# A change to a kernel

A Trainium2 kernel in raw Bass. Each change is traced through the code before it is run; then its result is given, and at the end why.

## The inputs

From the reference program:

~~~python
D_MODEL = 1024
BATCH = 1
SEQ = 512
DEPTH = 1
CTX_LEN = 256
GRID_W = 64
CHUNK = 128
ROWS_PER_CHUNK = CHUNK // GRID_W
EPS = 1e-6
SSD_HEAD_DIM = 64
SSD_HEADS = D_MODEL // SSD_HEAD_DIM
SSD_WIDTH = SSD_HEADS * SSD_HEAD_DIM
SSD_GROUPS = 4
SSD_STATE = 128
SSD_CONV = 3
DT_MIN = 0.001
DT_MAX = 0.1
GN = SSD_GROUPS * SSD_STATE
N_XBC = SSD_WIDTH + 2 * GN
N_SCAN = N_XBC + 2 * SSD_HEADS
MLP_WIDTH = D_MODEL
MLP_GROUP_DIM = 128
MLP_GROUPS = MLP_WIDTH // MLP_GROUP_DIM
N_IN = N_SCAN + SSD_WIDTH + 2 * MLP_WIDTH + 2 * D_MODEL
N_EXPERTS = 16
EXPERT_FF = D_MODEL
CAPACITY_FACTOR = 2
_first_inputs = first_inputs
_narrow_inputs = first_inputs
DEPTH_2 = 2
NA_HEADS = 8
NA_HEAD_DIM = 64
NA_WIDTH = NA_HEADS * NA_HEAD_DIM
NA_WIN_ROWS = 8
NA_WIN_COLS = 16
NA_COL_BLOCK = NA_WIN_COLS
NA_KEY_COL_BLOCK = 2 * NA_WIN_COLS
DIFF_HEADS = 4
DIFF_HEAD_DIM = 64
DIFF_QK_WIDTH = DIFF_HEADS * 2 * DIFF_HEAD_DIM
DIFF_V_WIDTH = DIFF_HEADS * 2 * DIFF_HEAD_DIM
MLA_HEADS = 8
def setup_inputs(seed=0):
    out = dict(first_inputs(seed))
    for name, value in second_inputs(seed + 1).items():
        if name != "x":
            out[name + "_2"] = value
    return out
def setup_inputs(seed=0):
    import zlib
    import numpy as np
    out = dict(_drawn_inputs(seed))
    spreads = {}
    factors = {'d_skip': 8.0,
     'b_gate_2': 8.0,
     'na_rpb_2': 25.328,
     'diff_lambda_2': 8.0,
     'diff_subln_g_2': 8.0,
     'mla_q_norm_g_2': 8.0,
     'mla_kv_norm_g_2': 8.0,
     'w_mla_qb_2': 4.893}
    for name, (base, spread) in spreads.items():
        noise = np.random.default_rng([zlib.crc32(name.encode()), seed]).standard_normal(out[name].shape)
        drawn = base * np.exp(spread * noise) if base else spread * noise
        out[name] = __import__('jax').numpy.asarray(drawn.astype(out[name].dtype))
    for name, factor in factors.items():
        out[name] = (out[name] * factor).astype(out[name].dtype)
    return out
~~~

## The kernel

This version passes the check below. Parts that the changes do not touch are left out, as marked.

~~~python
from contextlib import ExitStack
import numpy as np
import concourse.bass as bass
from concourse import mybir
F32 = mybir.dt.float32
ALU = mybir.AluOpType
ACT = mybir.ActivationFunctionType
AX = mybir.AxisListType
P = 128
D = 1024
KD = D // P
T = 512
TT = T // P
# ... lines 14 to 17 left out
PIECE, PIECES, HALVES = 2304, 3, 2
BANKS = 8
NEG = -1.0e30
HEADS, HDIM, GROUPS, STATE = 16, 64, 4, 128
HPG = HEADS // GROUPS
XBC = D + 2 * GROUPS * STATE
NSCAN = XBC + 2 * HEADS
EPS = 1e-6
EXPERTS, CAP = 16, 64
LAYERS = 2
# ... lines 28 to 36 left out
NA_HEADS, DF_HEADS, MLA_HEADS = 8, 4, 8
# ... lines 38 to 40 left out
QRANK, KVRANK, ROPE_D = 384, 256, 32
NLATENT = QRANK + KVRANK + 4 * ROPE_D
UNIT_LAG = 2
# ... lines 44 to 50 left out
        self.base, self.pos = [0] * self.n, 0
# ... lines 52 to 55 left out
        ring = Ring(self.full[first:last], self.free[first:last], self.step, self.given)
        ring.base = (self.reached() if self.reps else self.base)[first:last]
        return ring
    def joined(self, *parts):
        self.base = [b for ring in parts for b in ring.reached()]
        self.pos, self.reps = 0, 0
    def begin(self, keys, reps=1):
# ... lines 63 to 66 left out
        for k, key in enumerate(keys):
# ... lines 68 to 73 left out
    def filled(self, eng, key, i=0):
        slot, before = self.use[key]
        eng.wait_ge(self.full[slot], i * (self.step * self.count[slot]) + self.step * (before + 1))
    def filled_too(self, eng, key, later, i=0):
        if self.use[key][0] != self.use[later][0]:
            self.filled(eng, key, i)
    def vacant(self, eng, key, i=0):
        slot, before = self.use[key]
        if before + self.given:
            eng.wait_ge(self.free[slot], i * self.count[slot] + before + self.given)
    def put(self, key):
        return self.full[self.use[key][0]]
    def done(self, key):
        return self.free[self.use[key][0]]
# ... lines 88 to 93 left out
    def filled(self, eng, key):
        eng.wait_ge(self.full[self.slot(key)], 16 * (self.no[key] // len(self.full) + 1))
    def vacant(self, eng, key):
        if self.no[key] >= len(self.full):
            eng.wait_ge(self.read, self.no[key] - len(self.full) + 1)
    def put(self, key):
        return self.full[self.slot(key)]
    def done(self, key):
        return self.read
TWINS = {}
def r32(ap):
    return bass.AP(tensor=TWINS[ap.tensor.name], offset=ap.offset, ap=[list(d) for d in ap.ap])
# ... lines 106 to 113 left out
        self.ring = self.sb("ring", [P, SLOTS, SLAB])
        self.slabs = Ring([self.sem(f"slab_full{i}") for i in range(SLOTS)],
                          [self.sem(f"slab_read{i}") for i in range(SLOTS)], 16)
        self.bank = [ctx.enter_context(nc.psum_tensor(f"bank{i}", [P, 512], F32)) for i in range(BANKS)]
        self.banks = Ring([self.sem(f"bank_full{i}") for i in range(BANKS)],
                          [self.sem(f"bank_read{i}") for i in range(BANKS)], 1)
        self.halves = Ring([self.sem(f"split_done{i}") for i in range(HALVES)],
                           [self.sem(f"split_read{i}") for i in range(HALVES)], 1)
        self.norm_sems = [self.sem("norm_" + n) for n in
                          ("summed", "centred", "squared", "square_read", "root", "scaled", "rounded", "ready")]
        self.vec = self.sb("vec", [P, NVEC])
# ... lines 125 to 133 left out
    def sem(self, name, ctx=None):
# ... lines 135 to 138 left out
    def c(self, name, rows=P):
        a, n = CON[name][:2]
        return self.con[0:rows, a:a + n]
    def ps(self, key):
        return self.bank[self.banks.slot(key)]
    def slab(self, key, k, n):
        return self.ring[:, self.slabs.slot(key), 0:k * n].rearrange("p (k n) -> p k n", k=k)
def load_slab(core, sp, key, src, i=0, at=0):
    _, k, n = src.shape
    core.slabs.vacant(sp, key, i)
    dst = core.ring[:, core.slabs.slot(key), at:at + k * n].rearrange("p (k n) -> p k n", k=k)
# ... lines 150 to 153 left out
        last = pe.matmul(out, lhs[k], rhs[k], start=k == 0, stop=k == n - 1)
# ... lines 155 to 157 left out
CPAD = 32
# ... lines 159 to 161 left out
        last = pe.matmul(out[rows, :], c[:, k, :], w[:, k, :], start=k < 4, stop=k >= 4)
# ... lines 163 to 168 left out
        last = pe.matmul(out[rows, :], c[:, 4 * half + k, :], w[:, k, :], start=half == 0, stop=half == 1)
# ... lines 170 to 172 left out
        last = pe.transpose(out[:, m * P:(m + 1) * P], rows[:, m * P:(m + 1) * P], core.c("ident"))
    return last
def fold_modulation(dve, core, s, ps):
    dst = core.mod[:, 4 * s:4 * s + 4, :]
    four = ps[:, :].rearrange("p (m j c) -> p m c j", m=4, j=4)[:, :, 0:2, :]
    return dve.tensor_reduce(dst, four, AX.X, ALU.add)
def front(core, ctx, a):
    core.stage = "front_"
    nc, I = core.nc, core.ins
    TA = T + CTX
    NM = XBC // P
    sem = lambda n: core.sem(n, ctx)
# ... lines 185 to 189 left out
    rstd = core.sb("rstd", [P, TA], ctx)
    scale1 = core.sb("scale1", [P, KD, 2], ctx)
    dtw = core.sb("dtw", [P, 6, CT + TT, 2 * HEADS], ctx)
    raw, mag, ex, one_ex, ln_ex, rest = (dtw[:, k] for k in range(6))
# ... lines 194 to 222 left out
    keys = ["sq_l", "sq_c", "rms_l", "rms_c", ("ada", 0)]
# ... lines 224 to 311 left out
            def three(out, w, xs, waits):
                for k in range(KD):
                    if waits is not None:
                        pe.wait_ge(a.split, SPLIT_NO[waits, k])
                    (wh, wl), (xh, xl) = (w[0][:, k, :], w[1][:, k, :]), xs[k]
                    for n, (x, y) in enumerate(((wh, xh), (wh, xl), (wl, xh))):
                        last = pe.matmul(out, r32(x), r32(y), start=k == n == 0, stop=k == KD - 1 and n == 2)
                        if to_tell and (k < KD - 1 or n < 2):
                            last.then_inc(to_tell.pop(0), 1)
                return last
# ... lines 322 to 353 left out
                act.activation(rstd[:, lo:hi], core.ps(name)[:, 0:hi - lo], ACT.Sqrt, bias=core.c("eps6"), scale=1.0 / 32)\
# ... lines 355 to 517 left out
    core.stage = "scan_"
    nc = core.nc
    sem = lambda n: core.sem(n, ctx)
# ... lines 521 to 549 left out
    keys = ["sums", ("curve", 0), ("curve", 1)] + [("cb", t) for t in range(TT)]
    first = outs[0]
# ... lines 552 to 828 left out
def mixer_source(core, key):
    I = core.ins
    n, s, h = key
    first = {"z": NSCAN, "u": NSCAN + D, "v": NSCAN + 2 * D, "ga": NSCAN + 3 * D, "gb": NSCAN + 4 * D}
    w, c0 = (I["w_in"], first[n]) if n in first else ({"pa": I["w_pa"], "pb": I["w_pb"], "wo": I["w_o"]}[n], 0)
    return w_tiles(w, 512 * h, 512, c0 + 512 * s, 512)
def mixer_raw(core, p):
    at = core.slabs.slot(MIXER_PIECES[p]) * MIXER_PIECE
    return core.ring[:, :, :].rearrange("p a b -> p (a b)")[:, at:at + MIXER_PIECE]
def mixer_hi(core, p):
    at = (SLOTS + core.halves.slot(MIXER_PIECES[p])) * MIXER_PIECE
# ... lines 840 to 845 left out
    key = MIXER_PIECES[p]
# ... lines 847 to 849 left out
    at = (SLOTS + HALVES) * MIXER_PIECE
# ... lines 851 to 857 left out
    key = MIXER_PIECES[p]
# ... lines 859 to 871 left out
    core.stage = "mixer_"
    nc, I = core.nc, core.ins
    sem = lambda n: core.sem(n, ctx)
# ... lines 875 to 878 left out
    gate = core.sb("gate", [P, 4, T], ctx)
# ... lines 880 to 885 left out
    mv = core.sb("mv", [P, TT, 2], ctx)
# ... lines 887 to 921 left out
    keys = []
# ... lines 923 to 945 left out
            def three(out, lhs, rhs, half):
                for k in range(4):
                    for step, (x, y) in enumerate(((lhs[k][0], rhs[k][0]), (lhs[k][0], rhs[k][1]), (lhs[k][1], rhs[k][0]))):
                        last = pe.matmul(out, r32(x), r32(y), start=half == 0 and k == step == 0,
                                         stop=half == 1 and k == 3 and step == 2)
                        if to_tell and (k < 3 or step < 2):
                            last.then_inc(to_tell.pop(0), 1)
                return last
# ... lines 954 to 1274 left out
    core.stage = "router_"
    nc, I = core.nc, core.ins
    sem = lambda n: core.sem(n, ctx)
    strips = square_sum(core)
    raw = core.sb("raw", [P, TT, EXPERTS + 1], ctx)
    rstd = core.sb("rstd", [P, TT], ctx)
# ... lines 1281 to 1397 left out
def experts(core, ctx, b):
    core.stage = "experts_"
    nc = core.nc
    sem = lambda n: core.sem(n, ctx)
# ... lines 1402 to 1413 left out
        sem(n) for n in ("xg_done", "act_half", "hid_done", "ht_done", "y_done", "pick_done", "gates_done", "rows_done"))
# ... lines 1415 to 1433 left out
    with nc.Block() as block:
# ... lines 1435 to 1491 left out
                    last = pe.transpose(mix_ps(("put", i))[:, t * P:(t + 1) * P], gates[:, t, :], core.c("ident"))
# ... lines 1493 to 1529 left out
        def _(act):
# ... lines 1531 to 1537 left out
            def gathered(i):
                for hh in (0, 1):
                    key = ("xg", i, hh)
                    mix_banks.filled(act, key)
                    for m in range(4 * hh, 4 * hh + 4):
                        last = act.activation(xg[:, m, :], every(mix_ps(key), m - 4 * hh), ACT.Identity,
                                              bias=core.mod[:, 3 * KD + m, 0:1], scale=b.scale2[:, m:m + 1])
# ... lines 1545 to 1558 left out
                act.activation(put_of(i), mix_ps(("put", i))[:, :], ACT.Identity, accum_out=gate_of(i))\
# ... lines 1560 to 1578 left out
        def _(dve):
# ... lines 1580 to 1585 left out
            def rest_of_y(i):
                for hh in (0, 1):
                    key, cols = ("d", i, hh), slice(512 * hh, 512 * hh + 512)
# ... lines 1589 to 1599 left out
            for i in range(PAIRS):
                for hh in (0, 1):
                    dve.wait_ge(act_half, ACT_HALF["silu"] + 4 * i + hh)
                    gu_banks.filled(dve, ("u", i, hh))
                    dst = hid[:, 512 * hh:512 * hh + 512]
# ... lines 1605 to 1625 left out
class Norm:
    def __init__(self, core, per, sq, rstd, warm, banks, spread, before=0):
        self.spread = spread
        self.core, self.per, self.sq, self.before = core, per, sq, before
        self.rstd, self.warm, self.banks = rstd, warm, banks
        self.deep, self.last_summand = sq.shape[1], core.x[:, KD - 1, :]
        self.summed, self.centred, self.squared, self.square_read, self.root, self.scaled, self.rounded, self.ready = core.norm_sems
        self.inverse = core.counted[10]
    def ps(self, key):
        return self.core.bank[self.banks.slot(key)]
    def at(self, i, n, k, each=KD):
        return i * (self.per * each) + (self.before + n) * each + k
    def quarters(self, pe, n, mean, sq, start, stop):
        for q in range(TT):
            last = pe.matmul(self.ps(("var", n))[CPAD * q:CPAD * q + CPAD, 0:P], mean[:, 0:CPAD], sq[:, q * P:(q + 1) * P],
                             start=start, stop=stop)
# ... lines 1642 to 1646 left out
        core, banks = self.core, self.banks
        banks.vacant(pe, ("mean", n), i)
        pe.wait_ge(self.summed, self.at(i, n, 1, 2))
        pe.matmul(self.ps(("mean", n))[:, :], core.c("mean_d"), self.rstd[:, :], start=True, stop=False)
        pe.wait_ge(self.summed, self.at(i, n, 2, 2))
        pe.matmul(self.ps(("mean", n))[:, :], core.c("mean_d"), self.last_summand, start=False, stop=True)\
# ... lines 1653 to 1661 left out
        for sem in told:
# ... lines 1663 to 1669 left out
            last = pe.matmul(self.ps(("rstd", n))[:, q * P:(q + 1) * P], self.spread[:, q * P:(q + 1) * P], self.rstd[:, 0:P],
                             start=True, stop=True)
# ... lines 1672 to 1680 left out
    def vector(self, dve, i, n, gain, shift, src=None, meanwhile=None, final=False):
        core, banks = self.core, self.banks
# ... lines 1683 to 1685 left out
            last = dve.tensor_tensor(src[:, k, :], src[:, k, :], self.ps(("mean", n))[:, :], ALU.subtract)
# ... lines 1687 to 1693 left out
        dve.wait_ge(self.root, self.at(i, n, 1, 1))
# ... lines 1695 to 1697 left out
        for k in range(KD):
            last = dve.scalar_tensor_tensor(out=core.x[:, k, :], in0=src[:, k, :], scalar=gain(k),
                                            in1=self.ps(("rstd", n))[:, :], op0=ALU.mult, op1=ALU.mult)
            if k == KD - 1:
                last.then_inc(banks.done(("rstd", n)), 1)
# ... lines 1703 to 1709 left out
    def rest(self, dve, i, n, k, shift):
        x = self.core.x[:, k, :]
        dve.wait_ge(self.rounded, self.at(i, n, k + 1))
        dve.scalar_tensor_tensor(out=r32(x), in0=x, scalar=shift(k), in1=r32(self.core.x_hi[k]),
                                 op0=ALU.add, op1=ALU.subtract).then_inc(self.ready, 1)
    def scalar(self, act, i, n, shift, src=None, eps="eps5", final=None):
        core, banks = self.core, self.banks
# ... lines 1717 to 1724 left out
        act.activation(self.rstd[:, 0:P], self.ps(("var", n))[:, 0:P], ACT.Sqrt, bias=core.c(eps))\
           .then_inc(banks.done(("var", n)), 1)
        act.drain().then_inc(self.root, 1)
        for k in range(KD):
            act.wait_ge(self.scaled, self.at(i, n, k + 1))
            x = core.x[:, k, :]
            if final is None:
                act.activation(r32(core.x_hi[k]), x, ACT.Identity, bias=shift(k)).then_inc(self.rounded, 1)
            else:
                act.activation(x, x, ACT.Identity, bias=shift(k)).then_inc(final, 1)
def layer_plan():
# ... lines 1736 to 1738 left out
    feats = lambda name, hh: [("feat", name, m) for m in (2 * hh, 2 * hh + 1)]
    toks = lambda name, hh: [("tok", name, t, hh) for t in range(TT)]
    def turned(hh):
        a, b = feats("dfq", hh), feats("dfk", hh)
# ... lines 1743 to 1750 stand in the diff
        return [(kind, b, m) for c in range(4) for kind in ("gate", "branch") for m in (2 * c, 2 * c + 1)]
    first, last = len(units) // 3, len(units) + UNIT_LAG + 1
    fills = [(0, first // 2 - 1, feats("naq", 1) + feats("nak", 1) + toks("nav", 1)),
             (first // 2 - 1, first - 1, turned(0)),
             (first - 1, first + first // 2 - 1, turned(1)),
             (first + first // 2 - 1, 2 * first, latent),
             (2 * first, 2 * first + 4, queries),
             (2 * first + 4, 2 * first + 5, [("turns", h) for h in range(DF_HEADS)]),
             (2 * first + 5, last, gated(0) + gated(1))]
# ... lines 1760 to 1787 left out
LATENT_ROOT = {"q": 10, "kv": 6}
LATENTS = {"kv": (0, 2), "q": (2, 3)}
# ... lines 1790 to 1793 left out
def layers(core, ctx, out):
    core.stage = "layers_"
    nc, I = core.nc, core.ins
    sem = lambda n: core.sem(n, ctx)
    con2 = core.sb("con2", [P, NCON2], ctx)
    c2 = lambda n: con2[:, CON2[n][0]:CON2[n][0] + CON2[n][1]]
    x, x_hi, banks = core.x, core.x_hi, core.banks
    slabs, halves = core.slabs.part(0, PIECES), core.halves.part(0, HALVES)
    lv = core.sb("lv", [P, NLAYER], ctx)
    vec = lambda n, k=0: lv[:, LAYER[n][0] + k:LAYER[n][0] + k + 1]
    work = core.sb("work", [P, WORK * T], ctx)
    work_tile = lambda n: work[:, n * T:(n + 1) * T]
    tile = lambda name, m: work_tile(TILES[name][m])
    raw_at = lambda i, key: slabs.slot((i, key)) * PIECE
    hi_at = lambda i, key: (PIECES + halves.slot((i, key))) * PIECE
    heads_out = core.sb("heads_out", [P, 3, 4, T], ctx)
# ... lines 1810 to 1818 left out
    norm = Norm(core, 2, p[:, 2:6, :], rot, warm, banks, c2("spread"), before=1)
# ... lines 1820 to 1837 left out
    LATENT = 5
# ... lines 1839 to 1845 left out
    keys = []
    for e in plan:
        if e[0] == "scores":
# ... lines 1849 to 1858 stand in the diff
    seen = lambda u: near(u[2]) if u[0] == "na" else (0, TT)
    W, L0, G0 = "w_in_2", 3072, 3072 + NLATENT
    source = {}
    for g, names in enumerate((("naq", "nak", "nav"), ("dfq", "dfk", "dfv"))):
        source |= {(n, hh): (W, 0, D, 512 * (3 * g + k) + 256 * hh, 256) for hh in (0, 1) for k, n in enumerate(names)}
    source |= {("lat", c): (W, 0, D, L0 + 256 * c, 256) for c in range(3)}
    source |= {("mla", 0): ("w_mla_2", 0, 3 * 768), ("mla", 1): ("w_mla_2", 3 * 768, 2 * D)}
    for b in range(3):
        for c in range(4):
            source[("gate", b, c)] = (W, 0, D, G0 + b * D + 256 * c, 256)
            source[("branch", b, c)] = ("w_branch_2", BR * b, BR, 256 * c, 256)
    source |= {("wo", c): ("w_out_2", 0, D, 256 * c, 256) for c in range(4)}
# ... lines 1871 to 1877 stand in the diff
    def quarter(i, f, k, n, at=None):
        base = (raw_at if at is None else at)(i, ("ffn", f))
        return flat[:, base:base + 2 * KD * P].rearrange("p (k n) -> p k n", k=KD)[:, 4 * k:4 * k + 4, P * n:P * n + P]
    def slabs_of(e):
        if e[0] == "tok":
# ... lines 1883 to 1888 stand in the diff
    for e in plan:
        for key in slabs_of(e):
            n = split_no[key]
# ... lines 1892 to 1898 stand in the diff
    flat = core.ring[:, :, :].rearrange("p a b -> p (a b)")
    def parts(i, key):
        _, _, rows, _, cols = source[key]
        k, out = rows // P, []
# ... lines 1903 to 1914 stand in the diff
    slab_round, heads_round, heads_split, merged_round, merged_split, hidden_round, hidden_split, x_out = (
        sem(n) for n in ("slab_round", "heads_round", "heads_split", "merged_round", "merged_split", "hidden_round",
                         "hidden_split", "x_out"))
    hidden = lambda f: work_tile(f)
    def hidden_hi(f):
        if f < SOON:
            return heads_out[:, f // 4, f % 4, :]
        n = f - SOON
        return p[:, n, :] if n < 6 else pt[:, (n - 6) // 2, n % 2, :] if n < 10 else work_tile(KF + n - 10)
# ... lines 1924 to 1933 left out
    heads_flat = heads_out[:, :, :, :].rearrange("p a b t -> p (a b t)")
# ... lines 1935 to 1937 left out
                             heads_flat[:, (6 + 3 * par) * T:(9 + 3 * par) * T])
    spare = table[:, :, :].rearrange("p h n -> p (h n)")[:, 2 * T:4 * T].rearrange("p (a b n) -> p a b n", a=2, b=2)
    first_copy, fifth_copy = (lambda par: spare[:, 0, par, :]), (lambda par: spare[:, 1, par, :])
# ... lines 1941 to 1947 stand in the diff
     ) = core.counted[0:10]
    copied, rotated, max_done, exp_done, recip_done, scaled, combined, turned, head_done = (
        sem(n) for n in ("copied", "rotated", "max_done", "exp_done", "recip_done", "scaled", "combined", "turned", "head_done"))
    latent_squared, latent_root_done, latent_done = sem("latent_squared"), sem("latent_root_done"), sem("latent_done")
    level_root, levelled = sem("level_root"), sem("levelled")
    gate_done, branch_done, silu_done, hidden_done, out_done = (
        sem(n) for n in ("gate_done", "branch_done", "silu_done", "hidden_done", "out_done"))
# ... lines 1955 to 1958 left out
    with nc.Block() as block:
        @block.sync
        def _(sp):
            for i in range(LAYERS):
                def piece(key):
                    slabs.vacant(sp, (i, key))
                    name, c0, cols = source[key][0], source[key][-2], source[key][-1]
                    if key[0] == "mla":
                        src = I[name][i:i + 1, :, c0:c0 + cols].rearrange("a p n -> p (a n)")
                        sp.dma_start(flat[:, raw_at(i, key):raw_at(i, key) + cols], src).then_inc(slabs.put((i, key)), 16)
# ... lines 1969 to 1971 left out
                    sp.dma_start(whole(key, raw_at(i, key)).rearrange("p (k n) -> p k n", n=cols), src)\
                      .then_inc(slabs.put((i, key)), 16)
                keys = list(source)
# ... lines 1975 to 1994 left out
        def _(pe):
            lead_banks.vacant(pe, ("var", 0))
# ... lines 1997 to 2001 left out
            def layer(i):
                using, begun, to_tell = [], [], []
                def need(*keys):
# ... lines 2005 to 2016 stand in the diff
                def need_rest():
                    while begun:
                        halves.filled(pe, (i, begun.pop()))
                def chain(out, pairs, start=True, stop=True, parts_done=None, first=None):
                    for k, (lhs, rhs) in enumerate(pairs):
                        if first is not None and k == 3 * first:
                            need_rest()
                        if parts_done is not None and k % 3 == 0:
                            pe.wait_ge(parts_done[0], parts_done[1] + k // 3 + 1)
                        last = pe.matmul(out, lhs, rhs, start=start and k == 0, stop=stop and k == len(pairs) - 1)
                        if to_tell and k < len(pairs) - 1:
                            last.then_inc(to_tell.pop(0), 1)
                    return last
                def emit(key, lhs, rhs):
                    banks.vacant(pe, key, i)
                    chain(core.ps(key)[:, :], list(zip(lhs, rhs))).then_inc(banks.put(key), 1)
                def three(lhs, lhs_lo, rhs, rhs_lo):
                    return [(r32(a), r32(b)) for k in range(len(lhs))
                            for a, b in ((lhs[k], rhs[k]), (lhs[k], rhs_lo[k]), (lhs_lo[k], rhs[k]))]
                def by_feature(key, c0, rhs, rhs_lo, parts_done=None):
# ... lines 2037 to 2041 left out
                    chain(core.ps(key)[:, :], three([hi[:, k, c0:c0 + P] for k in range(n)], [lo[:, k, c0:c0 + P] for k in range(n)],
                                                    rhs, rhs_lo), parts_done=parts_done, first=tiles_first(slab)).then_inc(banks.put(key), 1)
                def couple(keys, fresh):
# ... lines 2045 to 2050 left out
                    for k in range(KD):
                        if k == tiles_first(slab):
                            need_rest()
                        pe.wait_ge(norm.ready, norm.at(i, fresh, k + 1))
                        for c, key in enumerate(keys):
                            cols = slice(c * P, (c + 1) * P)
                            for n, (a, b) in enumerate(((hi, x_hi), (hi, xs), (lo, x_hi))):
# ... lines 2058 to 2061 left out
                                elif to_tell:
                                    last.then_inc(to_tell.pop(0), 1)
# ... lines 2064 to 2086 left out
                            pe.matmul(core.ps(key)[:, :], tile("qr", a // 2)[r, q], tile("kr", a % 2)[r, :], start=False, stop=True)\
# ... lines 2088 to 2117 left out
                def seven_products(f):
# ... lines 2119 to 2123 left out
                    cut = lambda k, half: [ap[:, 256 * half:256 * half + 256] for ap in (x_hi[k], xs[k])]
                    tokens = {1: [cut(k, 0) for k in range(4)], 2: [cut(4 + k, 0) for k in range(4)], 3: [cut(4 + k, 1) for k in range(4)]}
                    tokens |= {m: [(t_hi[j][:, k, :], t_lo[j][:, k, :]) for k in range(4)] for m, j in ((5, 1), (7, 3), (6, 2), (4, 4))}
                    for m in SEVEN:
# ... lines 2128 to 2135 left out
                        for k in range(4):
                            b_hi, b_lo = tokens[m][k]
                            for j, (a, b) in enumerate(((hi, b_hi), (hi, b_lo), (lo, b_hi))):
# ... lines 2139 to 2142 left out
                                elif to_tell:
                                    last.then_inc(to_tell.pop(0), 1)
# ... lines 2145 to 2148 left out
                for e in plan:
# ... lines 2150 to 2156 left out
                    elif kind == "tok":
# ... lines 2158 to 2161 left out
                        chain(core.ps(e)[:, 0:256], three([x_hi[k][:, tok] for k in range(KD)], [xs[k][:, tok] for k in range(KD)],
                                                          [hi[:, k, :] for k in range(KD)], [lo[:, k, :] for k in range(KD)]),
                              first=tiles_first((e[1], e[3]))).then_inc(banks.put(e), 1)
# ... lines 2165 to 2170 left out
                    elif kind == "flip":
                        pe.wait_ge(rotated, i * SWAPS + swap_no[("swap", "kr", 0)] + 1)
# ... lines 2173 to 2179 left out
                    elif kind == "turns":
                        pe.wait_ge(levelled, i * TT + TT)
                        banks.vacant(pe, e, i)
                        for n in range(TT):
                            last = pe.transpose(core.ps(e)[:, n * P:(n + 1) * P], tile("df_out", n)[:, e[1] * P:(e[1] + 1) * P],
# ... lines 2185 to 2207 stand in the diff
                                   (heads_split, i * 12 + 4 * e[1]) if e[2] == 0 else None)
                    elif kind == "wo":
                        by_feature(e, (e[1] % 2) * P, [tile("merged_hi", m) for m in range(KD)],
                                   [tile("merged", m) for m in range(KD)], (merged_split, i * KD) if e[1] == 0 else None)
                    elif kind == "norm":
                        if e[1] == 1:
                            need()
                        norm.tensor(pe, i, e[1], to_tell if e[1] == 1 else ())
# ... lines 2216 to 2234 left out
        def _(act):
            def layer(i):
                def round_slab(key, i=i):
                    slabs.filled(act, (i, key))
                    halves.vacant(act, (i, key))
                    for hi, raw in zip(both_parts(key, hi_at(i, key)), both_parts(key, raw_at(i, key))):
                        act.activation(r32(hi), raw, ACT.Identity).then_inc(slab_round, 1)
                def round_sums(f):
                    n, (lo, hi) = i * ST + st_no(f), both_sums(st_no(f) % 2)
                    sums_made.wait(act, n + 1)
                    if n >= 2:
                        sums_read.wait(act, n - 1)
                    act.activation(r32(hi), lo, ACT.Identity).then_inc(sums_round.sem, 1)
                def round_quarters(f):
                    sums_made.wait(act, i * ST + st_no(f) + 1)
                    round_slab(("ffn", f))
                def round_t(order):
                    for j in order:
                        t_made.wait(act, i * 4 + T_ORDER.index(j) + 1)
                        act.activation(r32(spots[j][0]), spots[j][1], ACT.Identity).then_inc(t_round.sem, 1)
                def gate_curve(f):
                    gate_made.wait(act, i * ST + st_no(f) + 1)
# ... lines 2257 to 2276 left out
                for e in plan:
# ... lines 2278 to 2309 left out
                    elif kind == "feat":
                        copy(e, tile(e[1], e[2]), scale=0.125 if e[1] == "naq" else 1.0)
                        if e[1] == "lat" and e[2] < LATENT:
                            act.activation(tile("latent_sq", e[2]), tile("lat", e[2]), ACT.Square).then_inc(latent_squared, 1)
# ... lines 2314 to 2317 left out
                    elif kind == "scores":
                        u = e[1:]
                        act.wait_ge(max_done, i * UNITS + unit_no[u] + 1)
                        for j in (0, 1):
                            s, key = slot(u, j), (*e, j)
                            bias, total = negmax[:, s:s + 1], sums[:, s:s + 1]
# ... lines 2324 to 2348 left out
                    elif kind == "level":
                        act.activation(ssq[:, :, :], ssq[:, :, :], ACT.Sqrt, scale=1.0 / P, bias=core.c("eps6"))
                        act.drain().then_inc(level_root, 1)
                    elif kind == "turns":
                        banks.filled(act, e, i)
                        act.activation(heads_out[:, 1, e[1], :], core.ps(e)[:, :], ACT.Identity, scale=lam[:, 5:6])\
                           .then_inc(banks.done(e), 1)
# ... lines 2356 to 2364 stand in the diff
                            if e[1] != 1:
                                heads = i * HEADS_ALL + head_no[("values", "na" if e[1] == 0 else "ml", 3, TT - 1)] + 1
                                act.wait_ge(head_done, heads)
                            if e[1]:
                                banks.filled_too(act, ("branch", e[1] - 1, KD - 1), e, i)
                            for k in range(4):
                                act.activation(r32(tile("heads_hi", k)), heads_out[:, e[1], k, :], ACT.Identity)\
# ... lines 2372 to 2389 left out
                    elif kind == "branch" and e[1] == 2:
                        act.wait_ge(branch_done, i * GATES + branch_no[e] + 1)
                        act.activation(r32(tile("merged_hi", e[2])), tile("merged", e[2]), ACT.Identity, scale=0.5).then_inc(merged_round, 1)
# ... lines 2393 to 2395 left out
        def _(dve):
            dve.nop().then_inc(layer_done, 1)
# ... lines 2398 to 2401 left out
            def layer(i):
                def rest(tile, hi, rounded, count, done):
                    dve.wait_ge(rounded, count)
                    dve.tensor_tensor(r32(tile), tile, r32(hi), ALU.subtract).then_inc(done, 1)
                def rest_of_slab(key, i=i):
                    for n, (raw, hi) in enumerate(zip(both_parts(key, raw_at(i, key)), both_parts(key, hi_at(i, key)))):
                        rest(raw, hi, slab_round, 2 * (i * len(split_keys) + split_no[key]) + n + 1,
                             halves.put((i, key)) if n else first_split.sem)
# ... lines 2410 to 2412 left out
                def maximum(u):
                    (kind, a, n), s = u, slot(u)
                    for j in (0, 1):
                        key, col = ("scores", *u, j), negmax[:, s + j:s + j + 1]
                        banks.filled(dve, key, i)
                        if kind == "na":
# ... lines 2419 to 2425 left out
                            bias = table[:, NA_HEADS - 1 - (2 * a + j), last:last + 1]
                            bias = bass.AP(tensor=bias.tensor, offset=bias.offset,
# ... lines 2428 to 2507 left out
                for e in plan:
# ... lines 2509 to 2574 left out
                    elif kind == "swap":
                        banks.filled(dve, e, i)
                        src, t = tile(e[1], e[2]), e[1][0] if e[1][0] == "d" else "m"
                        dve.tensor_tensor(rot[:, :], core.ps(e)[:, :], c2(t + "sin"), ALU.mult).then_inc(banks.done(e), 1)
# ... lines 2579 to 2588 left out
                    elif kind == "level":
# ... lines 2590 to 2592 left out
                        for n in range(TT):
                            dst = tile("df_out", n).rearrange("p (h c) -> p h c", h=DF_HEADS)
                            dve.tensor_tensor(dst, dst, ssq[:, n, :].unsqueeze(2).broadcast_to([P, DF_HEADS, P]), ALU.mult)\
# ... lines 2596 to 2609 stand in the diff
                        banks.filled(dve, e, i)
                        dst = tile("merged", e[2]) if e[1] == 0 else rot[:, :]
                        dve.scalar_tensor_tensor(out=dst, in0=side[:, n % 2, :], scalar=1.0, in1=core.ps(e)[:, :],
# ... lines 2613 to 2617 left out
                        dve.nop().then_inc(branch_done, 1)
# ... lines 2619 to 2624 left out
                    elif kind in ("wo", "fo"):
                        dst = x[:, e[1], :]
# ... lines 2627 to 2650 left out
        def _(pool):
            for i in range(LAYERS):
# ... lines 2653 to 2659 left out
                whole_made.wait(pool, i + 1)
# ... lines 2661 to 2667 left out
class Counted:
    def __init__(self, sem, base):
        self.sem, self.base = sem, base
    def wait(self, eng, n):
        eng.wait_ge(self.sem, self.base + n)
class Shared:
    pass
def build_program(nc, ins, out):
    ctx = ExitStack()
    with ctx:
# ... lines 2678 to 2717 left out
        flat = core.ring[:, :, :].rearrange("p a b -> p (a b)")
# ... lines 2719 to 2729 left out
def _rope_tables(first, half, period):
    cos, sin, swap = np.ones((P, T), np.float32), np.zeros((P, T), np.float32), np.zeros((P, P), np.float32)
# ... lines 2732 to 2795 left out
LAYER, NLAYER = _places(_LAYER)
def lay_out(x):
    f = lambda n: np.ascontiguousarray(np.asarray(x[n]))
    cols = lambda v: np.ascontiguousarray(v.reshape(-1, P).T)
# ... lines 2800 to 2853 left out
~~~

## The check

Each version is built for the chip and then run in the instruction-level simulator with its race detector on. The run must end, and the outputs must be finite and agree with the reference within bounds. A version can fail by a data race, a semaphore race, a deadlock, NaN or inf, wrong values, a read of memory that it has not written, or a refusal by the build. The simulator fills memory that was never written with NaN and refuses most reads of bytes that still belong to an earlier tile.

## Change 1, to the kernel above

~~~diff
--- before.py
+++ after.py
@@ -1743,8 +1743,9 @@
         q, k = [("swap", "dfq", e[2]) for e in a], [("swap", "dfk", e[2]) for e in b]
         v = toks("dfv", hh)
         return [a[0], a[1], q[0], b[0], q[1], b[1], k[0], v[0], k[1], v[1], v[2], v[3]]
-    latent = [("feat", "lat", 0), ("feat", "lat", 1), ("msq", "kv")] + [("feat", "lat", m) for m in range(2, 6)]
-    latent += [("msq", "q"), ("swap", "kr", 0)] + [("mv", t) for t in range(TT)]
+    latent = [("feat", "lat", 0), ("feat", "lat", 1), ("msq", "kv"), ("feat", "lat", 2), ("spread", "kv"), ("feat", "lat", 3),
+              ("lround", "kv"), ("feat", "lat", 4), ("lrest", "kv"), ("feat", "lat", 5)]
+    latent += [("msq", "q"), ("swap", "kr", 0), ("mv", 0), ("mv", 1), ("spread", "q"), ("mv", 2), ("lround", "q"), ("mv", 3), ("lrest", "q")]
     latent += [("kn", 0), ("kn", 1), ("flip",), ("qr", 0), ("qn", 0), ("swap", "qr", 0)]
     queries = [("qn", 1), ("qr", 1), ("qn", 2), ("qn", 3), ("swap", "qr", 1), ("kn", 2), ("kn", 3)]
     def gated(b):
@@ -1849,10 +1850,11 @@
             keys += [(*e, 0), (*e, 1)]
         elif e[0] == "turn":
             keys += turn_keys(e[1:])
-        elif e[0] != "level":
-            keys += {"norm": lambda: [("rstd", e[1]), ("mean", e[1]), ("var", e[1])],
+        elif e[0] not in ("level", "lround", "lrest"):
+            keys += {"norm": lambda: [("mean", e[1]), ("var", e[1]), ("rstd", e[1])],
                      "st": lambda: [(*e, r) for r in SEVEN]}.get(e[0], lambda: [e])()
     banks.begin(keys, reps=LAYERS)
+    print("BANKKEYS", len(keys) % BANKS)
     def near(n):
         lo, hi = max(n - 1, 0), min(n + 1, NBLK - 1)
         return lo, hi - lo + 1
@@ -1871,7 +1873,7 @@
     source |= {("ffn", f): ("w_ffn_in_2", 0, D, 2 * P * f, 2 * P) for f in range(KF)}
     source |= {("fo", m, hh): ("w_ffn_out_2", FF // 2 * hh, FF // 2, P * m, P) for m in range(KD) for hh in (0, 1)}
     slabs.begin([(i, key) for i in range(LAYERS) for key in source])
-    split_keys = [k for k in source if k[0] != "mla"]
+    split_keys = list(source)
     halves.begin([(i, key) for i in range(LAYERS) for key in split_keys])
     split_no = {k: n for n, k in enumerate(split_keys)}
     seven = lambda key: key[0] == "ffn" and key[1] in SEVENS
@@ -1883,6 +1885,8 @@
             return [(e[1], e[3])]
         if e[0] in ("feat", "gate", "branch"):
             return [(*e[1 if e[0] == "feat" else 0:-1], e[-1] // 2)]
+        if e[0] in ("mv", "qn", "qr", "kn"):
+            return [("mla", 0), ("mla", 1)]
         return {"wo": lambda: [("wo", e[1] // 2)], "fg": lambda: [("ffn", e[1])], "st": lambda: [("ffn", e[1])],
                 "fo": lambda: [("fo", e[1], 0), ("fo", e[1], 1)]}.get(e[0], lambda: [])()
     due, placed = {}, 0
@@ -1892,7 +1896,7 @@
             if n == placed and n + 1 < len(split_keys):
                 placed += 1
                 nxt = split_keys[n + 1]
-                late = {("gate", 0, 0): ("kn", 2), ("branch", 0, 0): ("gate", 0, 1),
+                late = {("gate", 0, 0): ("kn", 2), ("mla", 1): ("msq", "q"), ("branch", 0, 0): ("gate", 0, 1),
                     ("dfq", 1): ("tok", "dfv", 1, 0), ("lat", 0): ("tok", "dfv", 1, 1)}
                 due.setdefault(late.get(nxt, e), []).append(nxt)
     assert sum(len(v) for v in due.values()) == len(split_keys) - 1
@@ -1903,12 +1907,12 @@
         for at in (hi_at(i, key), raw_at(i, key)):
             out.append(flat[:, at:at + k * cols].rearrange("p (k n) -> p k n", k=k))
         return out
+    size = lambda key: source[key][2] if key[0] == "mla" else source[key][2] // P * source[key][4]
+    tiles_first = lambda key: source[key][2] // P // 2
     def whole(key, at):
-        n = source[key][2] // P * source[key][4]
-        return flat[:, at:at + n]
-    tiles_first = lambda key: source[key][2] // P // 2
+        return flat[:, at:at + size(key)]
     def both_parts(key, at):
-        cut, end = tiles_first(key) * source[key][4], source[key][2] // P * source[key][4]
+        cut, end = size(key) // 2 if key[0] == "mla" else tiles_first(key) * source[key][4], size(key)
         return flat[:, at:at + cut], flat[:, at + cut:at + end]
     const_in, layer_done, params_in, table_in = sem("const_in"), sem("layer_done"), sem("params_in"), sem("table_in")
     lam_sums, lam_exps = sem("lam_sums"), sem("lam_exps")
@@ -1941,7 +1945,8 @@
     with_seventh = lambda par: rot[:, 256 * par:256 * par + 256]
     second = core.sb("second", [P, 2, 256], ctx)
     with_sixth = lambda par: second[:, par, :]
-    first_split = core.counted[11]
+    first_split, lat_round, lat_split, latent_inverse = core.counted[11:15]
+    lat_hi = lambda k: heads_out[:, 1, k, :] if k < 4 else heads_out[:, 2, 3, :]
     ST = len(SEVENS)
     st_no = lambda f: SEVENS.index(f)
     (product_copied, sums_made, sums_round, sums_split, sums_read, gate_made, whole_made, t_made, t_round, t_split
@@ -2005,12 +2010,11 @@
                     if using != list(keys):
                         for k in using:
                             to_tell.append(slabs.done((i, k)))
-                            if k[0] != "mla":
-                                to_tell.append(halves.done((i, k)))
+                            to_tell.append(halves.done((i, k)))
                         using[:] = keys
                         for k in keys:
                             if k[0] == "mla":
-                                slabs.filled(pe, (i, k))
+                                halves.filled(pe, (i, k))
                             else:
                                 first_split.wait(pe, i * len(split_keys) + split_no[k] + 1)
                         begun[:] = [k for k in keys if k[0] != "mla"]
@@ -2185,23 +2189,46 @@
                                                 core.c("ident"))
                         last.then_inc(banks.put(e), 1)
                     elif kind == "msq":
-                        (first, n), mat = LATENTS[e[1]], "mean_" + e[1]
+                        (first, n), mean = LATENTS[e[1]], c2("mean_" + e[1])
+                        if e[1] == "q":
+                            need()
+                            while to_tell:
+                                pe.nop().then_inc(to_tell.pop(0), 1)
                         pe.wait_ge(latent_squared, i * LATENT + sum(LATENTS[e[1]]))
-                        emit(e, [c2(mat)] * n, [tile("latent_sq", first + j) for j in range(n)])
+                        banks.vacant(pe, e, i)
+                        for j in range(n):
+                            for q in range(TT):
+                                last = pe.matmul(core.ps(e)[CPAD * q:CPAD * q + CPAD, 0:P], mean[:, 0:CPAD],
+                                                 tile("latent_sq", first + j)[:, q * P:(q + 1) * P], start=j == 0, stop=j == n - 1)
+                        last.then_inc(banks.put(e), 1)
+                    elif kind == "spread":
+                        banks.vacant(pe, e, i)
+                        latent_inverse.wait(pe, i * 2 + (e[1] == "q") + 1)
+                        for q in range(TT):
+                            last = pe.matmul(core.ps(e)[:, q * P:(q + 1) * P], c2("spread")[:, q * P:(q + 1) * P],
+                                             work_tile(LATENT_ROOT[e[1]])[:, 0:P], start=True, stop=True)
+                        last.then_inc(banks.put(e), 1)
                     elif kind in ("mv", "qn", "qr", "kn"):
                         need(("mla", 0), ("mla", 1))
                         if e in (("mv", 0), ("qr", 0)):
-                            pe.wait_ge(latent_done, i * LATENT + sum(LATENTS["kv" if kind == "mv" else "q"]))
-                        wq, wkv = (flat[:, raw_at(i, ("mla", j)):raw_at(i, ("mla", j)) + n].rearrange("p (k n) -> p k n", k=k)
-                                   for j, n, k in ((0, 3 * 768, 3), (1, 2 * D, 2)))
-                        ckv, cols = [tile("lat", k) for k in range(2)], slice(e[1] * P, (e[1] + 1) * P)
+                            lat_split.wait(pe, i * LATENT + sum(LATENTS["kv" if kind == "mv" else "q"]))
+                        wide = (3 * 768, 2 * D)
+                        (q_hi, v_hi), (q_lo, v_lo) = (
+                            [flat[:, at(i, ("mla", j)):at(i, ("mla", j)) + wide[j]].rearrange("p (k n) -> p k n", k=3 - j) for j in (0, 1)]
+                            for at in (hi_at, raw_at))
+                        cols = slice(e[1] * P, (e[1] + 1) * P)
+                        c_hi, c_lo = [lat_hi(k) for k in range(2)], [tile("lat", k) for k in range(2)]
                         if kind == "mv":
-                            emit(e, [c[:, cols] for c in ckv], [wkv[:, k, 512:1024] for k in range(2)])
+                            pairs = three([c[:, cols] for c in c_hi], [c[:, cols] for c in c_lo],
+                                          [v_hi[:, k, 512:1024] for k in range(2)], [v_lo[:, k, 512:1024] for k in range(2)])
                         elif kind == "kn":
-                            emit(e, [wkv[:, k, cols] for k in range(2)], ckv)
+                            pairs = three([v_hi[:, k, cols] for k in range(2)], [v_lo[:, k, cols] for k in range(2)], c_hi, c_lo)
                         else:
                             c0 = 512 * (kind == "qr") + e[1] * P
-                            emit(e, [wq[:, k, c0:c0 + P] for k in range(3)], [tile("lat", 2 + k) for k in range(3)])
+                            pairs = three([q_hi[:, k, c0:c0 + P] for k in range(3)], [q_lo[:, k, c0:c0 + P] for k in range(3)],
+                                          [lat_hi(2 + k) for k in range(3)], [tile("lat", 2 + k) for k in range(3)])
+                        banks.vacant(pe, e, i)
+                        chain(core.ps(e)[:, :], pairs).then_inc(banks.put(e), 1)
                     elif kind == "branch":
                         by_feature(e, (e[2] % 2) * P, [tile("heads_hi", k) for k in range(4)],
                                    [heads_out[:, e[1], k, :] for k in range(4)],
@@ -2356,9 +2383,14 @@
                         act.drain()
                     elif kind == "msq":
                         banks.filled(act, e, i)
-                        act.activation(work_tile(LATENT_ROOT[e[1]]), core.ps(e)[:, :], ACT.Sqrt, bias=core.c("eps6"))\
+                        act.activation(work_tile(LATENT_ROOT[e[1]])[:, 0:P], core.ps(e)[:, 0:P], ACT.Sqrt, bias=core.c("eps6"))\
                            .then_inc(banks.done(e), 1)
                         act.drain().then_inc(latent_root_done, 1)
+                    elif kind == "lround":
+                        first, n = LATENTS[e[1]]
+                        for k in range(first, first + n):
+                            act.wait_ge(latent_done, i * LATENT + k + 1)
+                            act.activation(r32(lat_hi(k)), tile("lat", k), ACT.Identity).then_inc(lat_round.sem, 1)
                     elif kind == "gate":
                         n = gate_no[e]
                         if e[2] == 0:
@@ -2596,14 +2628,25 @@
                                .then_inc(levelled, 1)
                     elif kind == "msq":
                         dve.wait_ge(latent_root_done, i * 2 + (e[1] == "q") + 1)
-                        root = work_tile(LATENT_ROOT[e[1]])
+                        root = work_tile(LATENT_ROOT[e[1]])[:, 0:P]
                         dve.reciprocal(root, root)
-                        dve.drain()
+                        dve.drain().then_inc(latent_inverse.sem, 1)
+                    elif kind == "spread":
+                        banks.filled(dve, e, i)
                         (first, k), gain = LATENTS[e[1]], f"mla_{e[1]}_norm_g_2"
                         for j in range(k):
                             dst = tile("lat", first + j)
-                            dve.scalar_tensor_tensor(out=dst, in0=dst, scalar=vec(gain, j), in1=root, op0=ALU.mult, op1=ALU.mult)\
-                               .then_inc(latent_done, 1)
+                            last = dve.scalar_tensor_tensor(out=dst, in0=dst, scalar=vec(gain, j), in1=core.ps(e)[:, :],
+                                                            op0=ALU.mult, op1=ALU.mult)
+                            if j == k - 1:
+                                last.then_inc(banks.done(e), 1)
+                                dve.drain().then_inc(latent_done, 1)
+                            else:
+                                last.then_inc(latent_done, 1)
+                    elif kind == "lrest":
+                        first, n = LATENTS[e[1]]
+                        for k in range(first, first + n):
+                            rest(tile("lat", k), lat_hi(k), lat_round.sem, lat_round.base + i * LATENT + k + 1, lat_split.sem)
                     elif kind == "branch":
                         n = branch_no[e]
                         dve.wait_ge(gate_done, i * GATES + n + 1)
~~~

### Trace

1. The hunks, in order.
 - Plan: `latent` gains ("spread",·), ("lround",·), ("lrest",·) entries around the feat and mv entries.
 - Bank keys: "lround"/"lrest" take none, "spread" takes one each; the norm keys become mean, var, rstd; a `print` is added.
 - `split_keys = list(source)`: ("mla",0) and ("mla",1) now pass through the two-slot `halves` ring.
 - `slabs_of` returns both mla keys for mv/qn/qr/kn; `late` gains ("mla",1): ("msq","q").
 - `size`, `whole` and `both_parts` handle the three-field mla sources.
 - Semaphores `lat_round, lat_split, latent_inverse` come from `core.counted[12:15]`; `lat_hi` lies in heads_out[1,0..3] and [2,3].
 - `need` now frees and awaits `halves` for mla keys.
 - PE: msq is quartered, spread is new, and the mla products take three terms.
 - ACT: msq on 128 columns, lround added. DVE: msq signals `latent_inverse`, spread and lrest added.

2. Latent arithmetic and its waits. msq writes bank rows 32q..32q+31, columns 0:128, for q = 0..3, so all 128 rows exist. ACT takes the root of `[:, 0:P]`, DVE inverts it, and `dve.drain().then_inc(latent_inverse.sem, 1)` gives 1 for kv and 2 for q in layer 0, which is what `i * 2 + (e[1] == "q") + 1` asks. The spread matmuls have stationary width 128 and moving width 128, at output columns 128q. Only the root's first 128 columns are read, and those are written. This closes.

3. `latent_done`: kv adds 2 (j = 0 on the instruction, j = 1 on the drain), q adds 3, in all 5 = LATENT per layer. lround waits for k+1, that is 1..5. lrest waits for `lat_round` 1..5 and raises `lat_split` to 5. mv 0 asks for 0+2 = 2 and qr 0 for 2+3 = 5. lrest kv precedes mv 0 and lrest q precedes qr 0 in the plan. This closes.

4. Does `lat_hi` clash with the head outputs? heads_out[1,·] is written by ACT for "turns" after `banks.filled(act, e, i)`. PE issues those transposes after every query product, and the Trainium skill's TensorE page says matmuls complete in program order. heads_out[2,3] belongs to the last mla head pair, whose products also follow the queries on PE. No fault shows in the printed lines.

5. mla sizes. ("mla",0) is 2304 columns, cut at 1152; ("mla",1) is 2048, cut at 1024. Both fit PIECE = 2304. `rest_of_slab` covers both parts with r32 writes, and the part n = 1 raises `halves.put`. `parts`, which unpacks five fields, is not called by the printed mla code. `halves.filled(pe, (i, k))` therefore waits for the complete split. This closes.

6. The numbers of the split keys. naq..dfv give 0..11, lat gives 12, 13, 14, then mla0 = 15, mla1 = 16, gate(0,0) = 17, branch(0,0) = 18. HALVES is 2. The lines of `begin` are left out, but a ring handed out in order gives mla0 slot 1, mla1 slot 0, gate(0,0) slot 1. Under any assignment there are only two slots, and PE needs both mla keys together: `need(("mla", 0), ("mla", 1))`.

7. When does each split run? lat2 is first used at feat lat 4, so mla0 is due there. It needs lat1's half, which `need` for lat2 puts in `to_tell` and the matmuls of feat lat 4 release. mla1 is due at ("msq","q") and needs lat2's half. PE calls `need()` there and runs `pe.nop().then_inc(to_tell.pop(0), 1)`, before waiting for `latent_squared`. No cycle so far.

8. Are those nops a completion signal? The Trainium skill's PSUM page says an increment on a nop can fire while an earlier matmul is in flight. For the half, ACT has already waited on the bank of feat lat 5 to copy it, so the overwrite by mla1 is ordered. For the raw slab, slot 14 mod 3 = 2 goes next to key 17, gate(0,0). The SP queue waits on `slabs.vacant`, which the nop can meet before feat lat 5 has finished its reads. That is a possible race on the raw slab. Whether the detector orders a nop after earlier PE reads is not shown.

9. Next, gate(0,0). Once ("mv",0) has moved `placed` past mla0 and mla1, the entry `("gate", 0, 0): ("kn", 2)` makes gate(0,0) due at kn 2. ACT's `round_slab` then does `halves.vacant(act, (i, key))`. Both halves hold mla0 and mla1, so the wait asks for the release of an mla half (mla0 under ring order).

10. Who releases mla0's half? The line is `to_tell.append(halves.done((i, k)))` inside `need`, and it runs only when the key list changes. mv, kn, qr and qn all call `need` with the same two keys, so nothing is appended. The printed elements after them ("flip", "turns") show no `need`. The added flush of `to_tell` sits only under `if e[1] == "q"` in msq. The next change of keys is gate(0,0) itself.

11. What happens at that change? `need` appends the four mla releases, then at once emits `first_split.wait(pe, i * len(split_keys) + split_no[k] + 1)`, which in layer 0 is 17 + 1 = 18. The releases ride on later matmuls by `last.then_inc(to_tell.pop(0), 1)` in `chain`. So PE waits for the split of gate(0,0) before any matmul can release mla0.

12. Can `first_split` reach 18 otherwise? Its 18th increment is `rest(...)` on gate(0,0) with n = 0, which waits for `slab_round` ≥ 2·17+1 = 35. That value comes from ACT's round of gate(0,0), which step 9 holds behind mla0's release. The cycle is ACT round → mla0 release → PE gate matmul → `first_split` 18 → ACT round. It does not depend on the position kn 2. ACT in fact stops there, so the later scores get no exponentials either.

13. Did the passing version avoid this for a visible reason? There, mla was outside `split_keys`: lat2 = 14, gate(0,0) = 15, whose half was lat1's, released long before. mla held only raw slabs, and gate(0,0)'s raw slab was lat2's. So the old deferred release of mla was harmless. Putting mla into `halves` makes it circular. Could an unseen `need()` on PE between kn 3 and gate(0,0) break it? Some PE lines are left out, but the late entry for branch(0,0) at ("gate",0,1), whose raw slab 18 mod 3 = 0 is mla0's, fits a release only at the first gate.

14. Remaining places. The norm order mean, var, rstd matches the order in which PE fills them. The print is inert. The length of `core.counted` is left out.

15. Weighing. The raw-slab nop of step 8 is only a possible fault. The cycle of step 12 is met on every schedule in layer 0, at ACT's entry for kn 2, with PE stopping once it lacks ACT's results. The forecast is that the run never ends: a deadlock over the halves ring.

Verdict before the run: it deadlocks (chance of passing: 7 in 100).

### Result

The version failed with a data race.

~~~text
RaceCondition: Single-core race (core 0)
WRITE(ring) without proper synchronization with prior op READ(ring_r) which is PE instruction #5265, but this WRITE is only synchronized with PE instructions through #5260. The current op is SDMA packets on HWDGE queue of SP (qSPDynamicHW) engines 0,1,2,3,4,5,6,7,8,9,10,11,12,13,14,15 (#287 on engine 0).
Prior Instruction I-10289 :  PE Matmult out=[dt.float32@bank7_set:[[512, 128], [1, 512]]] in=[dt.float32r@experts_x_hi_r_set+512:[[2560, 128], [1, 512]], dt.float32r@ring_r_set+4864:[[13056, 128], [1, 128]]] start_tensor_calc=False stop_tensor_calc=False tile_size=(128, 128) tile_position=(0, 0) 
Current Instruction I-8414 :  SP DMACopy wait:S[slab_read2]>=17 out=[dt.float32@ring_set+4608:[[13056, 128], [256, 8], [1, 256]]] in=[dt.float32@in_w_in_2_set+3840:[[6912, 128], [884736, 8], [1, 256]]] queue=qSPDynamicHW mode=Copy oob_is_err=True cce_op=AluOpType.bypass single_packet=False ant_dge_precooked=True  update:S[slab_full2]+=16
~~~

## Trying a fix

Step 8 found it: `slab_read2` >= 17 is met by `pe.nop()`, so the SP load of gate(0,0), at w_in_2 column 3840, overwrites slot 2 unordered with PE read #5265. Later PE matmuls must carry these releases. Steps 9 to 12's circular mla release needs the same supply.

~~~diff
--- before.py
+++ after.py
@@ -1897,5 +1897,5 @@
                 placed += 1
                 nxt = split_keys[n + 1]
-                late = {("gate", 0, 0): ("kn", 2), ("mla", 1): ("msq", "q"), ("branch", 0, 0): ("gate", 0, 1),
+                late = {("gate", 0, 0): ("turns", 3), ("mla", 1): ("msq", "q"), ("branch", 0, 0): ("gate", 0, 1),
                     ("dfq", 1): ("tok", "dfv", 1, 0), ("lat", 0): ("tok", "dfv", 1, 1)}
                 due.setdefault(late.get(nxt, e), []).append(nxt)
@@ -2183,4 +2183,5 @@
                         values(e[1:])
                     elif kind == "turns":
+                        need()
                         pe.wait_ge(levelled, i * TT + TT)
                         banks.vacant(pe, e, i)
@@ -2188,4 +2189,6 @@
                             last = pe.transpose(core.ps(e)[:, n * P:(n + 1) * P], tile("df_out", n)[:, e[1] * P:(e[1] + 1) * P],
                                                 core.c("ident"))
+                            if to_tell and n < TT - 1:
+                                last.then_inc(to_tell.pop(0), 1)
                         last.then_inc(banks.put(e), 1)
                     elif kind == "msq":
@@ -2193,6 +2196,4 @@
                         if e[1] == "q":
                             need()
-                            while to_tell:
-                                pe.nop().then_inc(to_tell.pop(0), 1)
                         pe.wait_ge(latent_squared, i * LATENT + sum(LATENTS[e[1]]))
                         banks.vacant(pe, e, i)
@@ -2201,4 +2202,6 @@
                                 last = pe.matmul(core.ps(e)[CPAD * q:CPAD * q + CPAD, 0:P], mean[:, 0:CPAD],
                                                  tile("latent_sq", first + j)[:, q * P:(q + 1) * P], start=j == 0, stop=j == n - 1)
+                                if to_tell and (j < n - 1 or q < TT - 1):
+                                    last.then_inc(to_tell.pop(0), 1)
                         last.then_inc(banks.put(e), 1)
                     elif kind == "spread":
~~~

The two lat releases ride on `msq` q matmuls, which complete after the feature matmuls. The four mla releases ride on transposes of turns 0 and 1, before ACT rounds gate(0,0) at turns 3, so neither the race nor the half cycle remains. The new risk is that left-out code handles due slabs differently at `turns`, or that the new latent buffers hide another race. The counts are unchanged, so passing is somewhat more likely than not. Chance of passing: 66 in 100.

The patched version passed the check.

The pass bears out that matmul-carried releases order the gate(0,0) load; no version was run on a chip. The patch cures the race. "Later PE matmuls must carry these releases" is too strong: an increment on a drain would also do. No run tested the `turns` hunks or the `late` hunk alone, so the halves cycle is unproven. The `late` hunk moves the split of gate(0,0) from kn 2 to turns 3.

## Why change 1 failed

The Trainium skill's PSUM page decides it: a nop waits only until earlier instructions are dispatched, while an increment on a matmul fires at its completion, and matmuls complete in program order.

Before the change, the release rode on a matmul of the next user, popped in `chain`, behind all reads of the slab. A chip could be harmed too: gate weights may land while matmuls still read the slab.

The trace in hindsight. Step 8 found the fault and quoted the page that settles it, then left it as "a possible race" because the detector's view of a nop was said not to be shown. Step 15 ranked it behind the halves cycle. That order was wrong: SP can issue the gate(0,0) load once its wait on the slab's release is met, without waiting for ACT's entry for kn 2. The message's columns point to a product of feat lat 4, which reads the same slab just before the feat lat 5 that step 8 names.

The deadlock of steps 9 to 12 was not run. The printed lines support it, subject to unseen `need()` calls. The patched version does not have that cycle: `need()` in turns queues the mla releases, transposes of turns 0 and 1 carry them, and gate(0,0) is due at turns 3.

Step 13's account of the earlier halves was not run separately.

To carry over. When a change moves a buffer's release from an engine instruction onto a nop, treat the reads before the nop as unordered on every schedule, unless an explicit drain or a wait that covers those reads comes before the nop on its engine, or the writer also waits on something that is ordered after those reads complete. Then find the first write, by a DMA or by an engine, that waits on that semaphore. Rank it by that point, ahead of cycles that come later in the plan.
